# Transformer block: hybrid sparse attention, merge, projection, gated feed-forward, norms

A Trainium2 kernel in raw Bass, and a series of changes to it. Each change is traced through the code, then its result is given.

Weights stream through a `Ring`: the sync engine loads items into two raw slots, the scalar engine's `split_hi` copies the high part into one of four `hi` slots, and GpSimd's `split_lo` writes the remainder into the matching `lo` slot and raises `lo_done`. The tensor engine reads both slots in triple matmuls and releases them, which lets a later item take the slot. With `S` and `D` of 1024, `NT` and `KT` are 8, `HT` is 4, and the merge and the output projection take 16 steps each before two feed-forward halves. During the projection, normalized rows are transposed into `psT`, copied by `turned_h` on the scalar engine and finished by `h_lo` on the vector engine. Semaphore counts alone order the engines.

## The inputs

The reference program's inputs, by name, type and shape:

~~~text
x: float32 [1, 1024, 1024]
norm_mix: float32 [1, 1024]
w_in: float32 [1, 1024, 4316]
cmp_pos_k: float32 [1, 32, 64]
cmp_w1_k: float32 [1, 2048, 256]
cmp_w2_k: float32 [1, 256, 64]
cmp_pos_v: float32 [1, 32, 64]
cmp_w1_v: float32 [1, 2048, 256]
cmp_w2_v: float32 [1, 256, 64]
w_branch_nsa: float32 [1, 512, 1024]
w_branch_dsa: float32 [1, 512, 1024]
w_out: float32 [1, 1024, 1024]
norm_ffn: float32 [1, 1024]
w_gate: float32 [1, 1024, 2816]
w_up: float32 [1, 1024, 2816]
w_down: float32 [1, 2816, 1024]
norm_final: float32 [1024]
~~~

## The kernel

This version passes the check below. Parts that the changes do not touch are left out, as marked.

~~~python
from contextlib import ExitStack
import concourse.bass as bass
import numpy as np
from concourse import mybir
F32 = mybir.dt.float32
F32R = mybir.dt.float32r
BF16 = mybir.dt.bfloat16
I32 = mybir.dt.int32
ALU = mybir.AluOpType
ACT = mybir.ActivationFunctionType
X = mybir.AxisListType.X
P = 128
HD = 64
NEG = -1e30
BIG = 1e4
EPS = 1e-6
def nth(keys):
    return {k: n + 1 for n, k in enumerate(keys)}
def hybrid_block(nc, A, out, scratch):
    _, S, D = A["x"].shape
    FF = A["w_gate"].shape[2]
    NT, KT, FT = S // P, D // P, FF // P
    HALF, HT = S // 2, S // 2 // P
    H, KV, G = 8, 2, 4
    IH = 4
    TOPK = 256
    WIN = 512
    SLC, NSLC, TOPN = 64, S // 64, 8
    CSTR, CBLK = 16, 32
    NW = (S - CBLK) // CSTR + 1
    JP = CBLK // 2
    HH = A["cmp_w1_k"].shape[2] // P
    off = np.cumsum([0, 512, 128, 128, 128, 128, 128, 128, 24, 512, 64, 64, 256, 64, 4]).tolist()
    (_, o_kc, _, _, _, o_kwn, _, _, o_qb, o_kb, _, _, _, _, o_gm) = off
    IDX, QB, CMP, WKV, QA = "idx", "qb", "cmp", "win", "qa"
    ORDER = [IDX, QB, CMP, WKV, QA]
    COLS = {IDX: (o_kb, o_gm - o_kb), QB: (o_qb, 512), CMP: (o_kc, 512), WKV: (o_kwn, 280), QA: (0, 512)}
    ROPED = {IDX: [(0, 1), (128, 5)], QB: [(0, 8)], CMP: [(0, 2), (256, 2)], WKV: [(0, 2)], QA: [(0, 8)]}
    QBLK = {IDX: [(128, 4, 2)], QB: [(0, 8, 0)], CMP: [], WKV: [], QA: [(0, 8, 0)]}
    KBLK = {IDX: [(0, 0), (384, 6)], QB: [], CMP: [(256, 0), (320, 2)], WKV: [(0, 0), (64, 2)], QA: []}
    GROUPS = {IDX: [4, 4], QB: [4, 4], CMP: [4, 2], WKV: [4], QA: [4, 4]}
# ... lines 42 to 45 left out
    def sem(name):
        return ctx.enter_context(nc.semaphore(name))
    def sb(stack, name, shape, dt=F32):
        return stack.enter_context(nc.sbuf_tensor(name, shape, dt))
# ... lines 50 to 61 left out
    TK = list(range(TOPK // P, NT))
# ... lines 63 to 72 left out
    def score_of(i):
        return score[:, sc_at[i]:sc_at[i] + P * (i + 1)]
# ... lines 75 to 77 left out
    RAW, RING = 2, 4
    def ring_memory(stack, tag):
        return ([sb(stack, f"{tag}_raw{n}", [P, 1024]) for n in range(RAW)],
                [sb(stack, f"{tag}_hi{n}", [P, 1024], F32R) for n in range(RING)],
                [sb(stack, f"{tag}_lo{n}", [P, 1024], F32R) for n in range(RING)])
    raw1, hi1, lo1 = ring_memory(one, "w1")
    zs = [sb(one, f"z{n}", [P, 512]) for n in range(2)]
# ... lines 85 to 90 left out
    with ExitStack() as s:
        XR = 4
# ... lines 93 to 124 left out
    PR = 3
# ... lines 126 to 174 left out
    psA = ctx.enter_context(nc.psum_tensor("psA", [P, 4, 512], F32))
    psT = ctx.enter_context(nc.psum_tensor("psT", [P, 4, 512], F32))
    psA2, psT2 = (ps[:].rearrange("p (a b) c -> p a (b c)", a=2) for ps in (psA, psT))
    TURN_AT = [12, 13, 14, 14]
    OUT_AT = 6
    def chunk_items(src, first, width):
        return [[(src[:, 2 * n:2 * n + 2, first:first + width], 0, 2, width)] for n in range(KT // 2)]
    items1 = sum((chunk_items(w_in, *COLS[c]) for c in ORDER), [])
    NCH = len(items1)
# ... lines 184 to 198 left out
    Z_STEPS, G_STEPS = 8 * len(ORDER), 4 * KT
    free1 = [8 * (n // 4) + 7 if n < NCH else Z_STEPS + 2 * (n - NCH) + 1 for n in range(len(items1))]
    M_STEPS, O_STEPS, F_STEPS = 2 * KT, 2 * NT, FT
    free2 = [2 * j + 1 for j in range(KT)] + [M_STEPS + 8 * (n // 4) + 7 for n in range(8)]
    for t in range(2):
        at = M_STEPS + O_STEPS + 2 * F_STEPS * t
        free2 += [at + n // 2 for n in range(2 * FT)] + [at + FT + n for n in range(FT)]
    class Ring:
        def __init__(self, tag, items, free, raw, hi, lo):
            self.items, self.free, self.raw, self.hi, self.lo = items, free, raw, hi, lo
            self.gone = []
            self.raw_in = [sem(f"{tag}_raw_in{n}") for n in range(RAW)]
            self.hi_done, self.lo_done, self.freed = sem(f"{tag}_hi"), sem(f"{tag}_lo"), sem(f"{tag}_free")
            self.landed, total = [], [0] * RAW
            for n, parts in enumerate(items):
                total[n % RAW] += 16 * len(parts)
                self.landed.append(total[n % RAW])
        def due(self, step, depth):
            return [n for n in range(depth, len(self.items)) if self.free[n - depth] == step]
        def used(self, n):
            parts = self.items[n]
            return parts[-1][1] + parts[-1][2] * parts[-1][3]
        def load(self, sp, n):
            if n >= RAW:
                sp.wait_ge(self.lo_done, n - RAW + 1)
            for src, at, k, w in self.items[n]:
                dst = self.raw[n % RAW][:, at:at + k * w].rearrange("p (k w) -> p k w", k=k)
                sp.dma_start(dst, src).then_inc(self.raw_in[n % RAW], 16)
        def split_hi(self, act, n):
            act.wait_ge(self.raw_in[n % RAW], self.landed[n])
            if n >= RING:
                act.wait_ge(*self.gone[n - RING])
            u = self.used(n)
            nc.scalar.copy(self.hi[n % RING][:, 0:u], self.raw[n % RAW][:, 0:u]).then_inc(self.hi_done, 1)
        def split_lo(self, pool, n):
            pool.wait_ge(self.hi_done, n + 1)
            u = self.used(n)
            nc.gpsimd.tensor_tensor(self.lo[n % RING][:, 0:u], self.raw[n % RAW][:, 0:u],
                                    self.hi[n % RING][:, 0:u].bitcast(F32), ALU.subtract).then_inc(self.lo_done, 1)
        def parts(self, n, k):
            return tuple(x[n % RING][:, 0:self.used(n)].rearrange("p (k w) -> p k w", k=k)
                         for x in (self.hi, self.lo))
    w1 = Ring("w1", items1, free1, raw1, hi1, lo1)
# ... lines 242 to 246 left out
    NA = 2 * NT
    LAST = len(zsteps) - 1
# ... lines 249 to 252 left out
    NU = len(units)
    units += [("dsa", i, h) for i in range(NT) for h in range(H)]
    BR = {"slc": 0, "win": 1, "dsa": 2}
    def keys_of(a, i):
        n = min(i + 1, WIN // P + 1) if a == "win" else i + 1
        return i + 1 - n, n
    def seg(n):
        return [(c, min(c + 512, n * P)) for c in range(0, n * P, 512)]
    E_LAG, T_LAG, V_LAG, F_LAG, Y_LAG = 1, 2, 3, 4, 6
    STEPS6 = len(units) + Y_LAG + 2
    C_BIAS, C_MAX, C_EXP, C_SUM, C_RECIP, C_TURN, C_RANK, C_OUT = 1, 2, 4, 5, 6, 8, 8, 9
    def at(u):
        return units[u] if 0 <= u < len(units) else (None, None, None)
    def cmp_tile(u, stage):
        for i in range(NT):
            if u - stage == (16 * i - 6 if i else 0):
                return i
        return None
    def y_of(u):
        a, i, h = at(u - Y_LAG)
        return (a, i) if a in ("slc", "dsa") and h == H - 1 else None
# ... lines 274 to 288 left out
    def by_act(key):
        return key[0] == "cp" or (key[0] == "p" and (key[1] + key[2]) % 2 == 0)
# ... lines 291 to 348 left out
    def tok(i):
        return slice(P * i, P * (i + 1))
    def heads(ap, n):
        return ap.rearrange("p (h d) -> p h d", h=n)
    N_CONST1 = 9
    N_CONST6 = N_CONST1 + 1 + 11
    def windows(eng, n, done):
        for g in range(KV):
            src = kcvcT[HD * g:HD * (g + 1), n, :].rearrange("p (c s) -> p s c", s=CSTR)
            for u in range(2):
                for j in range(2):
                    last = eng.tensor_tensor(
                        xc[n][HD * u:HD * (u + 1), 8 * j:8 * j + 8, g, 0:NW], src[:, u::2, j:j + NW],
                        posc[n][HD * g:HD * (g + 1), CSTR * j + u:CSTR * (j + 1):2].unsqueeze(2).to_broadcast([HD, 8, NW]),
                        ALU.add)
                    last.then_inc(done, 1)
    def evac_p(eng, copy, v, act_side):
        a, i, h = at(v)
        for g, (c0, c1) in enumerate(seg(keys_of(a, i)[1])):
            key = ("p", v, g)
            if by_act(key) != act_side:
                continue
            eng.wait_ge(t_ps, g6[key] + 1)
            if v >= 2:
                eng.wait_ge(pv_ps, v - 1)
            copy(pT[v % 2][:, c0 // P:c1 // P, :].rearrange("p k t -> p (k t)"), psT[:, g6[key] % 2, 0:c1 - c0])\
                .then_inc(t_act if act_side else t_dve, 1)
    @block.sync
    def _(sp):
        def load_x(i):
            if i >= XR:
                sp.wait_ge(xs_done, i - XR + 1)
            sp.dma_start(xr[i % XR][:], x_rows[i]).then_inc(x_in[i % XR], 16)
# ... lines 382 to 388 left out
        for i in range(XR, NT):
            load_x(i)
        for n in range(RAW, RAW + RING):
            w1.load(sp, n)
        def spill(q):
# ... lines 394 to 404 left out
        for q in range(Z_STEPS + 3):
            if q < Z_STEPS:
                for n in w1.due(q, RAW + RING):
                    w1.load(sp, n)
            if q >= 3:
                spill(q - 3)
        for g in range(G_STEPS):
            for n in w1.due(Z_STEPS + g, RAW + RING):
                w1.load(sp, n)
            sp.wait_ge(g_out, g + 1)
            sp.dma_start(gD[g // 2, :, HALF * (g % 2):HALF * (g % 2 + 1)], gst[g % 2][:])\
                .then_inc(g_stored[g % 2], 16)
        sp.wait_ge(g_ps, G_STEPS)
        sp.wait_ge(w1.lo_done, len(items1))
        sp.wait_ge(bl_done, Z_STEPS)
        sp.wait_ge(zt_ps, len(turned))
# ... lines 421 to 442 left out
        sp.wait_ge(t_dve, len(dve_took))
        for n in range(RAW + RING):
            w2.load(sp, n)
        sp.dma_start(gain2[:], A["norm_ffn"][0:1, :].to_broadcast([P, D])).then_inc(gain_in, 16)
        for m in range(M_STEPS):
            for n in w2.due(m - 2, RAW + RING):
                w2.load(sp, n)
            if m >= 2:
                sp.wait_ge(m_done, m - 1)
            j, half = m // 2, m % 2
            for b in range(2):
                sp.dma_start(gl[m % 2][:, b, :], gD[KT * b + j, :, HALF * half:HALF * (half + 1)])\
                    .then_inc(gl_in[m % 2], 16)
        sp.wait_ge(m_done, M_STEPS)
        for o in range(O_STEPS + 2):
            for n in w2.due(M_STEPS + o - 2, RAW + RING):
                w2.load(sp, n)
            if o >= O_STEPS:
                continue
            if o >= 2:
# ... lines 463 to 465 left out
        def store(i):
            sp.wait_ge(out_ready, i + 1)
            sp.dma_start(out_rows[i], hrow[:, i, :]).then_inc(stored, 16)
        for t in range(2):
            at_ = M_STEPS + O_STEPS + 2 * FT * t
            for f in range(FT):
                for n in w2.due(at_ + f, RAW + RING):
                    w2.load(sp, n)
                if t == 1 and OUT_AT <= f - 1 < OUT_AT + HT:
                    store(f - 1 - OUT_AT)
            for a in range(FT):
                for n in w2.due(at_ + FT + a, RAW + RING):
                    w2.load(sp, n)
                if t == 0 and a == FT // 2 - 1:
# ... lines 480 to 488 left out
        def made(ins):
            ins.then_inc(consts, 1)
            total[0] += 1
            pool.wait_ge(consts, total[0])
        def select(ap, keep, fill, first, per_row, pattern):
            made(pool.affine_select(out=ap, in_=ap, compare_op=keep, fill=fill, base=first,
                                    pattern=pattern, channel_multiplier=per_row))
# ... lines 496 to 524 left out
        def then(ins):
            ins.then_inc(pool_seq, 1)
            seq[0] += 1
            pool.wait_ge(pool_seq, seq[0])
        def block_scores(i):
            head = c_p[:].rearrange("p (a g) w -> p g a w", a=KV)
            then(nc.gpsimd.tensor_tensor(pg[:, :, 1:65], head[:, 0], head[:, 1], ALU.add))
            for g in range(2, G):
                then(nc.gpsimd.tensor_tensor(pg[:, :, 1:65], pg[:, :, 1:65], head[:, g], ALU.add))
            then(nc.gpsimd.tensor_tensor(bs[:], pg[:, :, 0:64:4], pg[:, :, 1:65:4], ALU.add))
            for k in (2, 3, 4):
                then(nc.gpsimd.tensor_tensor(bs[:], bs[:], pg[:, :, k:k + 64:4], ALU.add))
            then(nc.gpsimd.tensor_tensor(bs[:], bs[:], free_blk[:, i, :].unsqueeze(1).to_broadcast([P, KV, NSLC]), ALU.mult))
            nc.gpsimd.tensor_tensor(bs[:], bs[:], set_blk[:, i, :].unsqueeze(1).to_broadcast([P, KV, NSLC]), ALU.add)\
                .then_inc(bs_done, 1)
        def block_bias(i):
            n, w = 2 * (i + 1), P * (i + 1)
            pool.wait_ge(rank_done, i - TOPN // 2 + 1)
            pool.wait_ge(s_done, 16 * i)
            for a in range(KV):
                last = nc.gpsimd.tensor_copy(slcb[:, a, 0:w].rearrange("p (j s) -> p j s", s=SLC),
                                      rk[:, a, 0:n].unsqueeze(2).to_broadcast([P, n, SLC]))
            then(last)
            for a in range(KV):
                last = nc.gpsimd.tensor_tensor(slcb[:, a, w - P:w], slcb[:, a, w - P:w], causal[:, S - P:S], ALU.add)
            last.then_inc(sb_done, 1)
# ... lines 551 to 577 left out
    def _(act):
        a_ = nc.scalar
        for b in range(2):
# ... lines 581 to 593 left out
            for n in (2 * b, 2 * b + 1):
                w1.split_hi(act, n)
        def z_evac(q):
            c, i = zsteps[q]
# ... lines 598 to 655 left out
        def stage2(first, stop):
            for q in range(first, stop + 2):
                if q < stop:
                    for n in w1.due(q, RING):
                        w1.split_hi(act, n)
                    z_evac(q)
                if first <= q - 1 < stop:
                    block_hi(q - 1)
                if first <= q - 2 < stop:
                    turned_out(q - 2)
# ... lines 666 to 672 left out
        for g in range(G_STEPS):
            for n in w1.due(Z_STEPS + g, RING):
                w1.split_hi(act, n)
            act.wait_ge(g_ps, g + 1)
            if g >= 2:
# ... lines 678 to 691 left out
        for u in range(STEPS6):
# ... lines 693 to 703 left out
            v = u - E_LAG
            a, i, h = at(v)
            if a:
                n = P * keys_of(a, i)[1]
                act.wait_ge(s_done, v + 1)
                if v >= PR:
                    b, j, _ = at(v - PR)
                    act.wait_ge(t_ps, g6["p", v - PR, len(seg(keys_of(b, j)[1])) - 1] + 1)
                a_.activation(p_sb[v % PR][:, 0:n], s_sb[v % 2][:, 0:n], ACT.Exp, scale=-1.0,
                              bias=nmax[:, BR[a], i, h:h + 1],
                              accum_out=psum_p[:, BR[a], i, h:h + 1]).then_inc(p_done, 1)
            v = u - T_LAG
            if at(v)[0]:
                evac_p(act, a_.copy, v, True)
            i = cmp_tile(u, C_EXP)
            if i is not None:
                act.wait_ge(cs_out, i + 1)
                if i > TOPN // 2:
                    act.wait_ge(bs_done, i - TOPN // 2)
                a_.activation(c_p[:], c_s[:], ACT.Exp, scale=HD ** -0.5).then_inc(ce_done, 1)
        for n in range(RING):
            w2.split_hi(act, n)
        for m in range(M_STEPS):
            for n in w2.due(m, RING):
                w2.split_hi(act, n)
            act.wait_ge(m_done, m + 1)
            j, half = m // 2, m % 2
            a_.copy(mTh[:, j, HALF * half:HALF * (half + 1)], mf[m % 2][:]).then_inc(mh_done, 1)
        def squared(r, i, scratch):
            if r == 0 and i >= 1:
                act.wait_ge(hq_done, i)
            a_.activation(scratch, hrow[:, i, :], ACT.Square, accum_out=hstat[:, r, 0, i:i + 1]).then_inc(hq_done, 1)
        def root(r, c, n):
            act.wait_ge(hv_done, n)
            a_.activation(hstat[:, r, 2, c], hstat[:, r, 1, c], ACT.Sqrt).then_inc(hd_done, 1)
        def turned_h(i):
            b = i % HT
            for g in range(2):
                n = 2 * i + g
                act.wait_ge(ht_ps, n + 1)
                if n == 8:
                    act.wait_ge(f_ps, FT)
                a_.copy(hTh[:, 4 * g:4 * g + 4, tok(b)], psT[:, n % 4, :].rearrange("p (k t) -> p k t", k=4))\
                    .then_inc(hh_done, 1)
        def act_hi(fc):
            act.wait_ge(af_done, fc + 1)
            if fc >= FT:
                act.wait_ge(d_ps, 8)
            a_.copy(aTh[:, fc % FT, :], af[fc % 2][:]).then_inc(ah_done, 1)
        for o in range(O_STEPS):
            for n in (w2.due(M_STEPS + o - 1, RING) if o else []):
                w2.split_hi(act, n)
            if o >= NT:
                act.wait_ge(h_done, o + 1)
                squared(0, o - NT, squares[:])
            if o == O_STEPS - HT - 1:
                root(0, slice(0, HT), 1)
            for b in range(HT):
                if o == TURN_AT[b] + 1:
                    turned_h(b)
        for n in w2.due(M_STEPS + O_STEPS - 1, RING):
            w2.split_hi(act, n)
        root(0, slice(HT, NT), 2)
        for t in range(2):
            step = M_STEPS + O_STEPS + 2 * FT * t
            for f in range(FT):
                fc = FT * t + f
                for n in w2.due(step + f, RING):
                    w2.split_hi(act, n)
                act.wait_ge(f_ps, fc + 1)
                if fc >= 2:
                    act.wait_ge(af_done, fc - 1)
                if f < 2:
                    act.wait_ge(ht_ps, 2 * HT * (t + 1))
                a_.activation(sg[fc % 2][:], psA[:, 2 * (fc % 2), :], ACT.Silu).then_inc(sg_done, 1)
                if f >= 1:
                    act_hi(fc - 1)
                if t == 1 and f < HT:
                    if f == 0:
                        act.wait_ge(d_done, 8)
                    squared(1, f, psT2[:, f % 2, :])
                if t == 1 and f == OUT_AT - 1:
                    root(1, slice(0, HT), 3)
            act_hi(FT * t + FT - 1)
            for a in range(FT):
                for n in w2.due(step + FT + a, RING):
                    w2.split_hi(act, n)
                if t == 0 and a % 2 and a // 2 < HT:
                    turned_h(HT + a // 2)
        for b in range(HT):
            act.wait_ge(d_done, 12 + b + 1)
            if b >= 2:
                act.wait_ge(hq_done, NT + HT + b - 1)
            squared(1, HT + b, psA2[:, b % 2, :])
            root(1, slice(HT + b, HT + b + 1), 4 + b)
    @block.tensor
    def _(pe):
        def three(ps, pairs, start=True, stop=True):
            for n, ((ah, al), (bh, bl)) in enumerate(pairs):
                first, last = start and n == 0, stop and n == len(pairs) - 1
                pe.matmul(ps, ah, bh, start=first, stop=False)
                pe.matmul(ps, ah, bl, start=False, stop=False)
                mm = pe.matmul(ps, al, bh, start=False, stop=last)
            return mm
        def turn4(bank, blocks):
            for n, src in enumerate(blocks):
                mm = pe.transpose(bank[:, P * n:P * (n + 1)], src, ident[:])
            return mm
        pe.wait_ge(consts, 2)
        for n in range(NA):
            i, g = n // 2, n % 2
            pe.wait_ge(xs_done, i + 1)
            if n >= 4:
                pe.wait_ge(xl_done, n - 3)
            turn4(psT[:, n % 4, :], [xs[i % 2][:, P * k:P * (k + 1)] for k in range(4 * g, 4 * g + 4)]).then_inc(xt_ps, 1)
        def z_step(q):
            c, i = zsteps[q]
            width = COLS[c][1]
            if q >= 4:
                pe.wait_ge(z_out, q - 3)
            if q == NT:
                pe.wait_ge(sc_done, len(iunits))
            if q == 0:
                pe.wait_ge(xl_done, NA)
            for a in range(KT // 2):
                n = 4 * (q // NT) + a
                if i == 0:
                    pe.wait_ge(w1.lo_done, n + 1)
                hi, lo = w1.parts(n, 2)
                mm = three(psA[:, q % 4, 0:width],
                           [((xTh[:, 2 * a + k, tok(i)], xTl[:, 2 * a + k, tok(i)]), (hi[:, k, :], lo[:, k, :]))
                            for k in range(2)], a == 0, a == KT // 2 - 1)
# ... lines 836 to 849 left out
        def stage2(first, stop):
            for q in range(first, stop + 2):
                if q < stop:
                    z_step(q)
                if first <= q - 2 < stop:
                    z_turn(q - 2)
        def scores(ps, q_, k_hi, k_lo, n):
            for c0, c1 in seg(n):
                pe.matmul(ps[:, c0:c1], q_, k_hi[:, c0:c1], start=True, stop=False)
                mm = pe.matmul(ps[:, c0:c1], q_, k_lo[:, c0:c1], start=False, stop=True)
            return mm
# ... lines 861 to 868 left out
        for g in range(G_STEPS):
            n, half = NCH + g // 2, slice(HALF * (g % 2), HALF * (g % 2 + 1))
            pe.wait_ge(w1.lo_done, n + 1)
            if g < 4:
                pe.wait_ge(z_out, Z_STEPS - 3 + g)
# ... lines 874 to 900 left out
        def group(key):
            n = g6[key]
            if n >= 2:
                before = groups6[n - 2]
                pe.wait_ge(*((t_act, act_took[before]) if by_act(before) else (t_dve, dve_took[before])))
            return psT[:, n % 2, :]
        def accumulator(key):
            n = o6[key]
            if n >= 2:
                pe.wait_ge(o_out, o_took[opened[n - 2]])
            return psT[:, 2 + n % 2, :]
# ... lines 912 to 956 left out
                    ps, q_ = bank[:, HD * h:HD * (h + 1)], qt[i % 2][:, h, :]
                    pe.matmul(ps, q_, kcm[:, h // G, 0, :], start=True, stop=False)
                    mm = pe.matmul(ps, q_, kcm[:, h // G, 1, :], start=False, stop=True)
                mm.then_inc(t_ps, 1)
            i = cmp_tile(u, C_TURN)
            if i is not None:
                pe.wait_ge(cp_done, i + 1)
                turn4(group(("cp", i, 0)), [c_p[:, 2 * n:2 * n + 2, :].rearrange("p a w -> p (a w)") for n in range(4)])\
                    .then_inc(t_ps, 1)
            i = cmp_tile(u, C_OUT)
            if i is not None:
                pe.wait_ge(t_act, act_took["cp", i, 0])
                bank = group(("co", i, 0))
                for n in range(4):
                    mm = pe.matmul(bank[:, P * n:P * (n + 1)], c_pT[:, n, :], vbd[:, 2 * n // G, :], start=True, stop=True)
                mm.then_inc(t_ps, 1)
            if y_of(u):
                a, i = y_of(u)
                pe.wait_ge(*((y_done, 2 * i + 2) if a == "slc" else (o_out, o_took[a, i])))
                y = ya[(ysteps["y", a, i] - 1) % 2]
                turn4(group(("y", a, i)), [y[:, P * k:P * (k + 1)] for k in range(4)]).then_inc(t_ps, 1)
        pe.wait_ge(t_dve, len(dve_took))
        pe.wait_ge(s_done, len(units))
        for m in range(M_STEPS):
            j, half = m // 2, slice(HALF * (m % 2), HALF * (m % 2 + 1))
            pe.wait_ge(w2.lo_done, j + 1)
            if m >= 2:
                pe.wait_ge(m_done, m - 1)
            hi, lo = w2.parts(j, KT)
            for b, set_ in enumerate(("nsa", "dsa")):
                mm = three(psA[:, 2 * (m % 2) + b, :],
                           [((hi[:, 4 * b + k, :], lo[:, 4 * b + k, :]), (yTh[set_][:, k, half], yTl[set_][:, k, half]))
                            for k in range(4)])
            mm.then_inc(m_ps, 1)
        def turn_h(i):
            pe.wait_ge(hn_done, i + 1)
            for g in range(2):
                n = 2 * i + g
                if n >= 4:
                    pe.wait_ge(hl_done, n - 3)
                turn4(psT[:, n % 4, :], [hn[i % 2][:, P * k:P * (k + 1)] for k in range(4 * g, 4 * g + 4)])\
                    .then_inc(ht_ps, 1)
        for o in range(O_STEPS):
            n, i = o // NT, o % NT
            if o >= 4:
                pe.wait_ge(h_done, o - 3)
            else:
                pe.wait_ge(m_done, M_STEPS - 1 + o // 2)
            for a in range(KT // 2):
                item = KT + 4 * n + a
                if o == 0:
                    pe.wait_ge(ml_done, 4 * a + 3)
                elif o == HT:
                    pe.wait_ge(ml_done, M_STEPS)
                if i == 0:
                    pe.wait_ge(w2.lo_done, item + 1)
                hi, lo = w2.parts(item, 2)
                mm = three(psA[:, o % 4, :], [((mTh[:, 2 * a + k, tok(i)], mTl[:, 2 * a + k, tok(i)]), (hi[:, k, :], lo[:, k, :]))
                                              for k in range(2)], a == 0, a == KT // 2 - 1)
                if i == NT - 1 and a < KT // 2 - 1:
                    mm.then_inc(w2.freed, 1)
            mm.then_inc(o_ps, 1)
            for b in range(HT):
                if TURN_AT[b] == o:
                    turn_h(b)
        pe.wait_ge(h_done, O_STEPS - 2)
        item = KT + 8
        for t in range(2):
            pe.wait_ge(hl_done, 8 * (t + 1))
            for f in range(FT):
                fc = FT * t + f
                if fc == 1:
                    pe.wait_ge(h_done, O_STEPS)
                if t == 1 and f < 2:
                    pe.wait_ge(d_done, 4)
                if fc >= 2:
                    pe.wait_ge(af_done, fc - 1)
                for b in range(2):
                    pe.wait_ge(w2.lo_done, item + 1)
                    hi, lo = w2.parts(item, KT)
                    mm = three(psA[:, 2 * (fc % 2) + b, :],
                               [((hi[:, k, :], lo[:, k, :]), (hTh[:, k, :], hTl[:, k, :])) for k in range(KT)])
                    item += 1
                mm.then_inc(f_ps, 1)
            def down(n, a, b, item):
                banks, end = psA if n == 0 else psT, a == FT // 2 - 1
                if a == 0:
                    if n == 0:
                        pe.wait_ge(af_done, FT * (t + 1) - 1 + b // 2)
                    elif t == 1:
                        pe.wait_ge(d_done, 8)
                        pe.wait_ge(hd_done, 3)
                    else:
                        pe.wait_ge(hl_done, 2 * NT)
                hi, lo = w2.parts(item, 2)
                mm = three(banks[:, b, :],
                           [((aTh[:, 2 * a + k, tok(b)], aTl[:, 2 * a + k, tok(b)]), (hi[:, k, :], lo[:, k, :]))
                            for k in range(2)], a == 0, end)
                if end:
                    mm.then_inc(d_ps, 1)
                return mm
            for n in range(2):
                together = RING if (t, n) == (1, 1) else 1
                for a in range(FT // 2 - together + 1):
                    for k in range(together if a == FT // 2 - together else 1):
                        pe.wait_ge(w2.lo_done, item + k + 1)
                    pe.wait_ge(al_done, FT * t + 2 * a + 2)
                    if a == FT // 2 - together:
                        pe.wait_ge(al_done, FT * (t + 1))
                    for b in range(HT):
                        for k in range(together if a == FT // 2 - together else 1):
                            mm = down(n, a + k, b, item + k)
                    if a < FT // 2 - 1 and together == 1 or a < FT // 2 - together:
                        mm.then_inc(w2.freed, 1)
                    item += 1
                    if (t, n) == (0, 0) and a % 2 and a // 2 < HT:
                        turn_h(HT + a // 2)
    @block.vector
    def _(dve):
        v_ = nc.vector
        seq = [0]
        def signal(ins):
            ins.then_inc(dve_seq, 1)
            seq[0] += 1
            return seq[0]
        def then(ins):
            ins.then_inc(dve_seq, 1)
            seq[0] += 1
            dve.wait_ge(dve_seq, seq[0])
        def rstd(st, c):
            then(v_.reciprocal(st[:, 3, c], st[:, 2, c]))
            then(v_.tensor_tensor(st[:, 4, c], st[:, 3, c], st[:, 3, c], ALU.mult))
            then(v_.tensor_tensor(st[:, 4, c], st[:, 4, c], st[:, 1, c], ALU.mult))
            then(v_.tensor_scalar(st[:, 4, c], st[:, 4, c], -0.5, 1.5, ALU.mult, ALU.add))
            then(v_.tensor_tensor(st[:, 3, c], st[:, 3, c], st[:, 4, c], ALU.mult))
        def x_lo(i):
            for n in (2 * i, 2 * i + 1):
                g = n % 2
                dve.wait_ge(xh_done, n + 1)
                v_.tensor_tensor(xTl[:, 4 * g:4 * g + 4, tok(i)], psT[:, n % 4, :].rearrange("p (k t) -> p k t", k=4),
                                 xTh[:, 4 * g:4 * g + 4, tok(i)].bitcast(F32), ALU.subtract).then_inc(xl_done, 1)
        for b in range(2):
            c = slice(HT * b, HT * (b + 1))
            dve.wait_ge(sq_done, HT * (b + 1))
            v_.tensor_scalar(stat[:, 1, c], stat[:, 0, c], 1.0 / D, EPS, ALU.mult, ALU.add).then_inc(var_done, 1)
            dve.wait_ge(var_done, b + 1)
            dve.wait_ge(sd_done, b + 1)
            rstd(stat, c)
            for i in range(HT * b, HT * (b + 1)):
                if i == 0:
                    dve.wait_ge(gain_in, 16)
                if i >= 2:
                    dve.wait_ge(xt_ps, 2 * (i - 1))
# ... lines 1110 to 1127 left out
            def out_of(col, w):
                return (kcvc[q % 2] if c == CMP and col == 0 else r)[:, col:col + w]
# ... lines 1130 to 1169 left out
        NTK = len(TK)
        R = slice(0, NTK)
        def counts(threshold):
            done = []
            for n, i in enumerate(TK):
                if n >= 2:
                    dve.wait_ge(dve_seq, done[n - 2])
                done.append(signal(v_.tensor_scalar((tk_gt, tk_eq)[n % 2][:, 0:P * (i + 1)], score_of(i), threshold(n),
                                                    None, ALU.is_ge, ALU.add, accum_out=count[:, n:n + 1])))
            dve.wait_ge(dve_seq, done[-1])
        def bisect_start():
            dve.wait_ge(sc_done, len(iunits))
            counts(lambda n: 0.0)
            v_.memset(bit_cur[:], 0)
            then(v_.tensor_scalar(bit_flip[:, R], count[:, R], float(TOPK), -1.0, ALU.is_lt, ALU.mult))
        def bisect(bit):
            then(v_.tensor_scalar(bit_try[:, R], bit_cur[:, R], 1 << bit, None, ALU.bitwise_or))
            then(v_.tensor_tensor(bit_try[:, R], bit_try[:, R], bit_flip[:, R], ALU.bitwise_xor))
            counts(lambda n: bit_try[:, n:n + 1].bitcast(F32))
            then(v_.tensor_scalar(bit_keep[:, R], count[:, R], float(TOPK), float(1 << bit), ALU.is_ge, ALU.mult))
            then(v_.tensor_tensor(bit_cur[:, R], bit_cur[:, R], bit_keep[:, R], ALU.bitwise_or))
# ... lines 1191 to 1232 left out
        def cmp_bias(i):
            dve.wait_ge(t_ps, g6["cs", i, 0] + 1)
            if i == 0:
                dve.wait_ge(consts, N_CONST6)
            v_.tensor_tensor(c_s[:], heads(psT[:, g6["cs", i, 0] % 2, :], H),
                             cmpb[:, i, :].unsqueeze(1).to_broadcast([P, H, 64]), ALU.add).then_inc(t_dve, 1)
        def cmp_max(i):
            dve.wait_ge(t_dve, dve_took["cs", i, 0])
            v_.tensor_reduce(c_st[:, 0, :], c_s[:], X, ALU.max).then_inc(cm_done, 1)
        def cmp_sum(i):
            dve.wait_ge(ce_done, i + 1)
            return signal(v_.tensor_reduce(c_st[:, 1, :], c_p[:], X, ALU.add))
        def cmp_recip(i):
            dve.wait_ge(dve_seq, c_summed[i])
            if i == 0:
                then(v_.reciprocal(c_st[:, 2, :], c_st[:, 1, :]))
                v_.tensor_scalar(c_st[:, 2, :], c_st[:, 2, :], seen[:, 0:1], None, ALU.mult).then_inc(cr_done, 1)
            else:
                dve.wait_ge(cp_done, i)
                v_.reciprocal(c_st[:, 2, :], c_st[:, 1, :]).then_inc(cr_done, 1)
# ... lines 1253 to 1286 left out
        def row_recip(a, i):
            dve.wait_ge(p_done, units.index((a, i, H - 1)) + 1)
            return signal(v_.reciprocal(psum_r[:, BR[a], i, :], psum_p[:, BR[a], i, :]))
        def row_gate(a, i):
            branch, r = 1 if a == "slc" else 2, psum_r[:, BR[a], i, :]
            dve.wait_ge(dve_seq, rowed[a, i])
            return signal(v_.tensor_tensor(r, r, nsa_gate[:, i, H * branch:H * (branch + 1)], ALU.mult))
# ... lines 1294 to 1307 left out
        def cmp_out(i):
            n = ysteps["y", "slc", i]
            dve.wait_ge(t_ps, g6["co", i, 0] + 1)
            if n > 2:
                dve.wait_ge(t_ps, g6[groups_y[n - 3]] + 1)
            v_.tensor_tensor(heads(ya[(n - 1) % 2][:], H), heads(psT[:, g6["co", i, 0] % 2, :], H),
                             nsa_gate[:, i, 0:H].unsqueeze(2).to_broadcast([P, H, HD]), ALU.mult).then_inc(t_dve, 1)
# ... lines 1315 to 1346 left out
            if a and h == H - 1:
                scaled(a, i)
        def merged_lo(m):
            j, half = m // 2, slice(HALF * (m % 2), HALF * (m % 2 + 1))
            dve.wait_ge(mh_done, m + 1)
            v_.tensor_tensor(mTl[:, j, half], mf[m % 2][:], mTh[:, j, half].bitcast(F32), ALU.subtract).then_inc(ml_done, 1)
        for m in range(M_STEPS):
            dve.wait_ge(m_ps, m + 1)
            dve.wait_ge(gl_in[m % 2], 32 * (m // 2 + 1))
            if m >= 1:
                dve.wait_ge(m_done, m)
            v_.tensor_tensor(ma[:], psA[:, 2 * (m % 2), :], gl[m % 2][:, 0, :], ALU.mult)
            then(v_.tensor_tensor(mb[:], psA[:, 2 * (m % 2) + 1, :], gl[m % 2][:, 1, :], ALU.mult))
            if m >= 2:
                dve.wait_ge(mh_done, m - 1)
                dve.wait_ge(ml_done, m - 1)
            v_.tensor_tensor(mf[m % 2][:], ma[:], mb[:], ALU.add).then_inc(m_done, 1)
            if m >= 1:
                merged_lo(m - 1)
        merged_lo(M_STEPS - 1)
        def rooted(r, c, n, squares_done):
            dve.wait_ge(hq_done, squares_done)
            v_.tensor_scalar(hstat[:, r, 1, c], hstat[:, r, 0, c], 1.0 / D, EPS, ALU.mult, ALU.add).then_inc(hv_done, 1)
            dve.wait_ge(hv_done, n)
            dve.wait_ge(hd_done, n)
            rstd(hstat[:, r], c)
        def normed(i):
            if i >= 2:
                dve.wait_ge(ht_ps, 2 * (i - 1))
            v_.scalar_tensor_tensor(out=hn[i % 2][:], in0=hrow[:, i, :], scalar=hstat[:, 0, 3, i:i + 1], in1=gain2[:],
                                    op0=ALU.mult, op1=ALU.mult).then_inc(hn_done, 1)
        def h_lo(i):
            for g in range(2):
                n = 2 * i + g
                dve.wait_ge(hh_done, n + 1)
                v_.tensor_tensor(hTl[:, 4 * g:4 * g + 4, tok(i % HT)], psT[:, n % 4, :].rearrange("p (k t) -> p k t", k=4),
                                 hTh[:, 4 * g:4 * g + 4, tok(i % HT)].bitcast(F32), ALU.subtract).then_inc(hl_done, 1)
        def act_lo(fc):
            dve.wait_ge(ah_done, fc + 1)
            v_.tensor_tensor(aTl[:, fc % FT, :], af[fc % 2][:], aTh[:, fc % FT, :].bitcast(F32), ALU.subtract)\
                .then_inc(al_done, 1)
        def scaled_out(i):
            v_.scalar_tensor_tensor(out=hrow[:, i, :], in0=hrow[:, i, :], scalar=hstat[:, 1, 3, i:i + 1],
                                    in1=gain2[:], op0=ALU.mult, op1=ALU.mult).then_inc(out_ready, 1)
        def down_sum(t, n, b):
            dve.wait_ge(d_ps, 8 * t + 4 * n + b + 1)
            piece = hrow[:, HT * t + b, 512 * n:512 * (n + 1)]
            v_.tensor_tensor(piece, piece, (psA if n == 0 else psT)[:, b, :], ALU.add).then_inc(d_done, 1)
        for o in range(O_STEPS):
            n, i = o // NT, o % NT
            dve.wait_ge(o_ps, o + 1)
            dve.wait_ge(xl_in[o % 2], 16 * (o // 2 + 1))
            v_.tensor_tensor(hrow[:, i, 512 * n:512 * (n + 1)], psA[:, o % 4, :], xl[o % 2], ALU.add).then_inc(h_done, 1)
            if o == O_STEPS - HT - 1:
                rooted(0, slice(0, HT), 1, HT)
                dve.wait_ge(gain_in, 32)
                normed(0)
                normed(1)
            for b in range(HT):
                if o == TURN_AT[b] + 1:
                    h_lo(b)
                    if b + 2 < HT:
                        normed(b + 2)
        rooted(0, slice(HT, NT), 2, NT)
        for t in range(2):
            for f in range(FT):
                fc = FT * t + f
                dve.wait_ge(sg_done, fc + 1)
                if f < 2:
                    dve.wait_ge(ht_ps, 2 * HT * (t + 1))
                if fc >= 2:
                    dve.wait_ge(ah_done, fc - 1)
                    dve.wait_ge(al_done, fc - 1)
                v_.tensor_tensor(af[fc % 2][:], sg[fc % 2][:], psA[:, 2 * (fc % 2) + 1, :], ALU.mult).then_inc(af_done, 1)
                if f >= 1:
                    act_lo(fc - 1)
                if t == 1 and f == OUT_AT - 1:
                    rooted(1, slice(0, HT), 3, NT + HT)
                    dve.wait_ge(gain_in, 48)
                if t == 1 and OUT_AT <= f < OUT_AT + HT:
                    scaled_out(f - OUT_AT)
            act_lo(FT * t + FT - 1)
            if t == 0:
                dve.wait_ge(al_done, FT)
                normed(HT)
                normed(HT + 1)
                for b in range(HT):
                    h_lo(HT + b)
                    if b + 2 < HT:
                        normed(HT + b + 2)
            for n in range(2):
                for b in range(HT):
                    down_sum(t, n, b)
                    if (t, n) == (1, 1):
                        rooted(1, slice(HT + b, HT + b + 1), 4 + b, NT + HT + b + 1)
                        scaled_out(HT + b)
    ctx.close()
INS = ["x", "norm_mix", "w_in", "cmp_pos_k", "cmp_w1_k", "cmp_w2_k", "cmp_pos_v", "cmp_w1_v", "cmp_w2_v",
       "w_branch_nsa", "w_branch_dsa", "w_out", "norm_ffn", "w_gate", "w_up", "w_down", "norm_final"]
def rope_tables(seq):
    half = HD // 2
    freq = (10000.0 ** (-np.arange(half, dtype=np.float64) / half)).astype(np.float32)
    angle = np.arange(seq, dtype=np.float32)[:, None] * freq[None, :]
    cos, sin = np.cos(angle), np.sin(angle)
    return np.concatenate([cos, cos], 1), np.concatenate([-sin, sin], 1)
def kernel(**inputs):
    import concourse.bacc as bacc
    from concourse.bass_utils import run_bass_kernel_spmd
    nc = bacc.Bacc("TRN2", target_bir_lowering=False, num_devices=1)
    arrays = {name: np.ascontiguousarray(inputs[name]) for name in INS}
    seq, d = arrays["x"].shape[1:]
    arrays["rope_cos"], arrays["rope_sin"] = rope_tables(seq)
    feeds = {f"in_{name}_dram": a for name, a in arrays.items()}
    A = {name: nc.dram_tensor(f"in_{name}_dram", a.shape, F32, kind="ExternalInput").ap() for name, a in arrays.items()}
    out = nc.dram_tensor("out_dram", (1, seq, d), F32, kind="ExternalOutput").ap()
    nt = seq // P
    scratch = {name: nc.dram_tensor(f"scratch_{name}", shape, F32, kind="Internal").ap() for name, shape in {
# ... lines 1464 to 1469 left out
~~~

## The check

Each version is built for the chip and then run in the instruction-level simulator with its race detector on. The run must end, and the outputs must be finite and agree with the reference within bounds. A version can fail by a data race (a PSUM bank conflict among them), a semaphore race, a deadlock, NaN or inf, wrong values, a read of memory that it has not written, or a refusal by the build. The simulator fills memory that was never written with NaN and refuses most reads of bytes that still belong to an earlier tile.

## Change 1, to the kernel above

~~~diff
--- before.py
+++ after.py
@@ -751,7 +751,7 @@
                 act.wait_ge(d_ps, 8)
             a_.copy(aTh[:, fc % FT, :], af[fc % 2][:]).then_inc(ah_done, 1)
         for o in range(O_STEPS):
-            for n in (w2.due(M_STEPS + o - 1, RING) if o else []):
+            for n in w2.due(M_STEPS + o - 1, RING):
                 w2.split_hi(act, n)
             if o >= NT:
                 act.wait_ge(h_done, o + 1)
@@ -782,7 +782,7 @@
                     if f == 0:
                         act.wait_ge(d_done, 8)
                     squared(1, f, psT2[:, f % 2, :])
-                if t == 1 and f == OUT_AT - 1:
+                if t == 1 and f == HT:
                     root(1, slice(0, HT), 3)
             act_hi(FT * t + FT - 1)
             for a in range(FT):
~~~

The scalar engine's output-projection loop now calls `w2.due(M_STEPS + o - 1, RING)` at `o == 0` too, and `root(1, slice(0, HT), 3)` moves from `f == OUT_AT - 1` to `f == HT`. Two things are to be checked: whether every `w2` item passes through `split_hi` exactly once, and whether the vector engine can raise `hv_done` to 3 without a `Silu` that the scalar engine issues after that `root`.

With `KT` = 8, `free2[7]` is 2 * 7 + 1 = 15, so `w2.due(15, RING)` returns item 11. The merge loop calls `w2.due(m, RING)` at m = 15, and o = 0 now asks for the same step 15. Item 11 is split twice into `hi[3]`. Pool's `split_lo(11)` reads `hi[3]` once `hi_done` is 12. The repeat finds `raw_in[1]` and `gone[7]` already passed. ACT's wait on `m_done` 16 reaches back through `gl_in[1]` to SP's `load(12)`, which waited for `lo_done` 11: items 0 to 10 only. Nothing holds the second write until Pool has read, so they race.

The third `hv_done` increment comes from `rooted(1, slice(0, HT), 3, NT + HT)` at f = 5, behind DVE's wait for `sg_done` at FT + 6. ACT now blocks in `root` at f = 4 with FT + 5 `Silu` results issued; the next stands behind that `root`. This circle is a deadlock, but it lies in the second feed-forward half, so the race at o = 0 is met first.

Verdict: it fails with a data race.

Result: the version failed with a data race.

~~~text
RaceCondition: Single-core race (core 0)
WRITE(w2_hi3) without proper synchronization with prior op READ(w2_hi3) which is Pool instruction #166, but this WRITE is only synchronized with Pool instructions through #165.
Prior Instruction I-1078 :  PL TensorTensor wait:S[w2_hi]>=12 out=[dt.float32r@w2_lo3_set:[[1024, 128], [1, 1024]]] in=[dt.float32@w2_raw1_set:[[1024, 128], [1, 1024]], dt.float32@w2_hi3_set:[[1024, 128], [1, 1024]]] op=AluOpType.subtract  update:S[w2_lo]++1
Current Instruction I-3331 : ACT TensorCopy wait:S[m_ps]>=16 out=[dt.float32r@w2_hi3_set:[[1024, 128], [1, 1024]]] in=[dt.float32@w2_raw1_set:[[1024, 128], [1, 1024]]]  update:S[w2_hi]++1
~~~

## Change 2, to the kernel above

~~~diff
--- before.py
+++ after.py
@@ -753,6 +753,12 @@
         for o in range(O_STEPS):
             for n in (w2.due(M_STEPS + o - 1, RING) if o else []):
                 w2.split_hi(act, n)
+            for b in range(HT):
+                if o == TURN_AT[b] + 1:
+                    turned_h(b)
+            if o == O_STEPS - 1:
+                for n in w2.due(M_STEPS + o, RING):
+                    w2.split_hi(act, n)
             if o >= NT:
                 act.wait_ge(h_done, o + 1)
                 squared(0, o - NT, squares[:])
@@ -1056,7 +1062,7 @@
                     mm.then_inc(d_ps, 1)
                 return mm
             for n in range(2):
-                together = RING if (t, n) == (1, 1) else 1
+                together = 3 if (t, n) == (1, 1) else 1
                 for a in range(FT // 2 - together + 1):
                     for k in range(together if a == FT // 2 - together else 1):
                         pe.wait_ge(w2.lo_done, item + k + 1)
@@ -1402,11 +1408,6 @@
                 dve.wait_ge(gain_in, 32)
                 normed(0)
                 normed(1)
-            for b in range(HT):
-                if o == TURN_AT[b] + 1:
-                    h_lo(b)
-                    if b + 2 < HT:
-                        normed(b + 2)
         rooted(0, slice(HT, NT), 2, NT)
         for t in range(2):
             for f in range(FT):
~~~

The change adds `turned_h` calls and a `w2` split ahead of `squared` on the scalar engine, removes the vector loop's `h_lo` and `normed` calls at `TURN_AT[b] + 1`, and sets `together` to 3. Two things are to be checked: whether each `turned_h` and `split_hi` is issued exactly once, and whether `hn_done` and `hl_done` still reach every count the tensor engine awaits.

`TURN_AT` starts with 12, so the added loop calls `turned_h(0)` at o = 13, and the loop kept lower in the same body calls it again in that trip. Both copies write `hTh[:, 0:4, tok(0)]`. Between them ACT waits on `ht_ps` 2, `hq_done` 5, `h_done` 14 and `ht_ps` 1. Those count transposes, squares up to o = 12 and vector adds; none counts `hh_done`, which the first copy raises. The second write is unordered against the first: a data race. Items 16 to 19 are also split twice, at o = 15 and after the loop.

`normed(0)` and `normed(1)` at o = 11 leave `hn_done` at 2, and with no `h_lo` in the loop `hl_done` stays 0. PE's `turn_h(2)` at o = 14 waits for `hn_done` 3. DVE's next `normed` lies beyond its wait for `o_ps` 16, which PE raises only after `turn_h(2)`: a deadlock. The repeated copy at o = 13 needs no more than `o_ps` 14, so the race is met first.

Verdict: it fails with a data race.

Result: the version failed with a data race.

~~~text
RaceCondition: Single-core race (core 0)
WRITE(hTh) without proper synchronization with prior op WRITE(hTh) which is Activation instruction #780, but this WRITE is only synchronized with Activation instructions through #779.
Prior Instruction I-3358 : ACT TensorCopy wait:S[ht_ps]>=1 out=[dt.float32r@hTh_set:[[4096, 128], [512, 4], [1, 128]]] in=[dt.float32@psT_set:[[2048, 128], [1, 512]]]  update:S[hh]++1
Current Instruction I-3365 : ACT TensorCopy wait:S[ht_ps]>=1 out=[dt.float32r@hTh_set:[[4096, 128], [512, 4], [1, 128]]] in=[dt.float32@psT_set:[[2048, 128], [1, 512]]]  update:S[hh]++1
~~~

## Change 3, to the kernel above

~~~diff
--- before.py
+++ after.py
@@ -753,16 +753,17 @@
         for o in range(O_STEPS):
             for n in (w2.due(M_STEPS + o - 1, RING) if o else []):
                 w2.split_hi(act, n)
+            for b in range(HT):
+                if o == TURN_AT[b] + 1:
+                    turned_h(b)
+            if o == O_STEPS - 1:
+                for n in w2.due(M_STEPS + o, RING):
+                    w2.split_hi(act, n)
             if o >= NT:
                 act.wait_ge(h_done, o + 1)
                 squared(0, o - NT, squares[:])
             if o == O_STEPS - HT - 1:
                 root(0, slice(0, HT), 1)
-            for b in range(HT):
-                if o == TURN_AT[b] + 1:
-                    turned_h(b)
-        for n in w2.due(M_STEPS + O_STEPS - 1, RING):
-            w2.split_hi(act, n)
         root(0, slice(HT, NT), 2)
         for t in range(2):
             step = M_STEPS + O_STEPS + 2 * FT * t
@@ -1004,6 +1005,8 @@
                 pe.wait_ge(m_done, M_STEPS - 1 + o // 2)
             for a in range(KT // 2):
                 item = KT + 4 * n + a
+                if i == 0:
+                    pe.wait_ge(w2.lo_done, item + 1)
                 if o == 0:
                     pe.wait_ge(ml_done, 4 * a + 3)
                 elif o == HT:
@@ -1056,7 +1059,7 @@
                     mm.then_inc(d_ps, 1)
                 return mm
             for n in range(2):
-                together = RING if (t, n) == (1, 1) else 1
+                together = 3 if (t, n) == (1, 1) else 1
                 for a in range(FT // 2 - together + 1):
                     for k in range(together if a == FT // 2 - together else 1):
                         pe.wait_ge(w2.lo_done, item + k + 1)
@@ -1394,6 +1397,11 @@
             v_.tensor_tensor(piece, piece, (psA if n == 0 else psT)[:, b, :], ALU.add).then_inc(d_done, 1)
         for o in range(O_STEPS):
             n, i = o // NT, o % NT
+            for b in range(HT):
+                if o == TURN_AT[b] + 1:
+                    h_lo(b)
+                    if b + 2 < HT:
+                        normed(b + 2)
             dve.wait_ge(o_ps, o + 1)
             dve.wait_ge(xl_in[o % 2], 16 * (o // 2 + 1))
             v_.tensor_tensor(hrow[:, i, 512 * n:512 * (n + 1)], psA[:, o % 4, :], xl[o % 2], ALU.add).then_inc(h_done, 1)
@@ -1402,11 +1410,6 @@
                 dve.wait_ge(gain_in, 32)
                 normed(0)
                 normed(1)
-            for b in range(HT):
-                if o == TURN_AT[b] + 1:
-                    h_lo(b)
-                    if b + 2 < HT:
-                        normed(b + 2)
         rooted(0, slice(HT, NT), 2, NT)
         for t in range(2):
             for f in range(FT):
~~~

The change moves `turned_h` and the last projection split ahead of `squared`, moves `h_lo` and `normed` ahead of the `o_ps` wait, adds a `w2.lo_done` wait, and sets `together` to 3. Two things are to be checked: whether the reordered waits on `hh_done`, `ht_ps`, `hn_done` and `h_done` form no cycle, and whether the split before `squared(0, NT - 1, ...)` can complete without that `squared`.

At o = 13 `turned_h(0)` needs `ht_ps` 2, from PE's `turn_h(0)` at o = 12, which needed `hn_done` 1 from o = 11. `h_lo(0)` follows on `hh_done` 2, and `normed(2)` on `ht_ps` 2. At o = 14 the same calls use `ht_ps` 4 from PE's o = 13, and bring `hl_done` and `hn_done` to 4 before DVE waits for `o_ps` 15. `turn_h(2)` and `turn_h(3)` need no more, so `ht_ps` reaches 8 and o = 15 proceeds. PE's `h_done` wait there is 12. Within a step `turned_h` needs only PE's earlier turns and `h_lo` only `turned_h`; DVE's add and ACT's `squared` come after them, so no wait points forward.

The split at o = 15 takes items 16 to 19 and needs items 12 to 15 released by PE's o = 15 matmuls. `load(18)` and `load(19)` need `lo_done` 17 and 18, which follow splits 16 and 17. `squared(0, 7, ...)` raises `hq_done` to 8, which `rooted(0, slice(HT, NT), 2, NT)` awaits after DVE's loop, so the split does not hang on it.

The added `w2.lo_done` wait repeats a standing one, and `together` = 3 fits four slots: the last three items take slots that PE released before that trip.

Verdict: it passes the check.

Result: the version passed the check.

## Change 4, to the kernel above

~~~diff
--- before.py
+++ after.py
@@ -1008,8 +1008,6 @@
                     pe.wait_ge(ml_done, 4 * a + 3)
                 elif o == HT:
                     pe.wait_ge(ml_done, M_STEPS)
-                if i == 0:
-                    pe.wait_ge(w2.lo_done, item + 1)
                 hi, lo = w2.parts(item, 2)
                 mm = three(psA[:, o % 4, :], [((mTh[:, 2 * a + k, tok(i)], mTl[:, 2 * a + k, tok(i)]), (hi[:, k, :], lo[:, k, :]))
                                               for k in range(2)], a == 0, a == KT // 2 - 1)
~~~

The change removes the tensor engine's wait on `w2.lo_done` at `i == 0` in the output-projection loop. Two things are to be checked: whether the remaining waits at `o == 0` order each item's first matmul after the `split_hi` and `split_lo` that fill its slot, and whether the same holds at `o == NT`, where the next four items take over the ring's slots.

At o = 0 `item` is 8 + a, and `free2[6]` = 13 makes ACT split item 10 into `hi[2]` at merge step 13. PE enters on `m_done` 15, which is DVE's step 14. That step waited for `gl_in[0]` at 256, whose loads SP issued after `load(11)` and its wait for `lo_done` 10, so items 8 and 9 are covered. It also waited for `mh_done` 13, the ACT copy of step 12, issued before the step-13 split. At a = 2 PE adds only `ml_done` 11, which rests on `mh_done` 11, earlier still. No wait puts `split_hi(10)` before the matmul that reads `hi[2]`: a data race.

At o = `NT` = 8 the one wait left is `h_done` 5. Item 12 takes slot 0 from item 8, which PE releases at o = 7 with `mm.then_inc(w2.freed, 1)`. `split_hi(12)` must follow that release, while PE goes straight on to o = 8 without awaiting the refill. This second hole lies later than a = 2 of o = 0, which is met first.

Verdict: it fails with a data race.

Result: the version failed with a data race.

~~~text
RaceCondition: Single-core race (core 0)
READ(w2_hi2) without proper synchronization with prior op WRITE(w2_hi2) which is Activation instruction #765, but this READ is only synchronized with Activation instructions through #764.
Prior Instruction I-3319 : ACT TensorCopy wait:S[m_ps]>=14 out=[dt.float32r@w2_hi2_set:[[1024, 128], [1, 1024]]] in=[dt.float32@w2_raw0_set:[[1024, 128], [1, 1024]]]  update:S[w2_hi]++1
Current Instruction I-10600 :  PE Matmult wait:S[ml]>=11 out=[dt.float32@psA_set:[[2048, 128], [1, 512]]] in=[dt.float32r@w2_hi2_set:[[1024, 128], [1, 512]], dt.float32r@mTh_set+4096:[[8192, 128], [1, 128]]] start_tensor_calc=False stop_tensor_calc=False tile_size=(128, 128) tile_position=(0, 0) 
~~~

## Change 5, on top of change 3

~~~diff
--- before.py
+++ after.py
@@ -1005,8 +1005,6 @@
                 pe.wait_ge(m_done, M_STEPS - 1 + o // 2)
             for a in range(KT // 2):
                 item = KT + 4 * n + a
-                if i == 0:
-                    pe.wait_ge(w2.lo_done, item + 1)
                 if o == 0:
                     pe.wait_ge(ml_done, 4 * a + 3)
                 elif o == HT:
@@ -1059,7 +1057,7 @@
                     mm.then_inc(d_ps, 1)
                 return mm
             for n in range(2):
-                together = 3 if (t, n) == (1, 1) else 1
+                together = RING if (t, n) == (1, 1) else 1
                 for a in range(FT // 2 - together + 1):
                     for k in range(together if a == FT // 2 - together else 1):
                         pe.wait_ge(w2.lo_done, item + k + 1)
~~~

The change removes the `w2.lo_done` wait that stands before the `ml_done` waits in the output-projection loop, and sets `together` for the last down-projection pass to `RING` in place of 3. Two things are to be checked: whether each item's first matmul there still follows its `split_lo`, and whether the last `RING` items can all be resident before the tensor engine reads any of them.

In the version it starts from, `pe.wait_ge(w2.lo_done, item + 1)` under `if i == 0:` stands twice, before and after the `ml_done` waits, with no matmul between. The later one stays, ahead of `w2.parts(item, 2)`. Pool raises `lo_done` once per item, in `split_lo`, which itself waited for `hi_done` at n + 1, so the count covers both slots. PE awaits 9 to 12 at o = 0 and 13 to 16 at o = 8. The other steps read the same items, whose slots PE releases only at `i == NT - 1`.

In the last pass a ends at FT // 2 - 4, where PE waits for four items, in four distinct slots. Filling those slots needs the four items before them released; the nearest, at a = FT // 2 - 5, satisfies `a < FT // 2 - together` and raises `w2.freed` in its own trip. `load(n)` needs only `lo_done` n - 1, and ACT's loop over a for t = 1 holds nothing but splits. All four therefore become resident with no read of them, and no later item needs their slots.

Verdict: it passes the check.

Result: the version passed the check.
